# A change to a kernel

A Trainium2 kernel in raw Bass. Each change is traced through the code before it is run; then its result is given, and at the end why.

## The inputs

From the reference program:

~~~python
D_MODEL = 1024
BATCH = 1
SEQ = 512
DEPTH = 2
GRID_W = 64
NA_HEADS = 8
NA_HEAD_DIM = 64
NA_WIN_ROWS = 8
NA_WIN_COLS = 16
MLA_HEADS = 8
MLA_Q_RANK = 256
MLA_KV_RANK = 128
MLA_NOPE_DIM = 64
MLA_ROPE_DIM = 32
MLA_V_DIM = 64
ROPE_THETA = 10000.0
D_FF = 4 * D_MODEL
Q_BLOCK = 128
NORM_EPS = 1e-6
NA_WIDTH = NA_HEADS * NA_HEAD_DIM
MLA_WIDTH = MLA_HEADS * MLA_V_DIM
IN_SIZES = (NA_WIDTH, NA_WIDTH, NA_WIDTH, MLA_Q_RANK, MLA_KV_RANK, MLA_ROPE_DIM, 2 * D_MODEL)
IN_COLS = sum(IN_SIZES)
RPB_ROWS = 2 * NA_WIN_ROWS - 1
RPB_COLS = 2 * NA_WIN_COLS - 1
DEPTH_2 = 1
HEAD_DIM = 64
MIX_WIDTH = D_MODEL
GROUP_WIDTH = MIX_WIDTH // 4
CONV_WIDTH = 3
POOL_WINDOWS = (2, 4, 8, 16)
POOL_GROUP = GROUP_WIDTH // len(POOL_WINDOWS)
DSA_HEADS = GROUP_WIDTH // HEAD_DIM
IDX_HEADS = 8
IDX_DIM = 64
DSA_TOPK_MAX = 256
MOBA_HEADS = GROUP_WIDTH // HEAD_DIM
MOBA_BLOCK = 256
MOBA_TOPB_MAX = 3
REL_BUCKETS = 32
REL_MAX_DIST = 128
N_ATTN_HEADS = DSA_HEADS + MOBA_HEADS
def setup_inputs(seed=0):
    out = dict(first_inputs(seed))
    for name, value in second_inputs(seed + 1).items():
        if name != "x":
            out[name + "_2"] = value
    return out
def setup_inputs(seed=0):
    import zlib
    import numpy as np
    out = dict(_drawn_inputs(seed))
    spreads = {}
    factors = {'b_gate': 8.0,
     'rpb': 7.759,
     'g_q': 8.0,
     'g_kv': 3.471,
     'pool_scale_2': 3.005,
     'g_ple_2': 23.337}
    for name, (base, spread) in spreads.items():
        noise = np.random.default_rng([zlib.crc32(name.encode()), seed]).standard_normal(out[name].shape)
        drawn = base * np.exp(spread * noise) if base else spread * noise
        out[name] = __import__('jax').numpy.asarray(drawn.astype(out[name].dtype))
    for name, factor in factors.items():
        out[name] = (out[name] * factor).astype(out[name].dtype)
    return out
~~~

## The kernel

This version passes the check below. Parts that the changes do not touch are left out, as marked.

~~~python
from collections import Counter
from contextlib import ExitStack, contextmanager
import numpy as np
import concourse.bass as bass
from concourse import mybir
F32 = mybir.dt.float32
F32R = mybir.dt.float32r
I32 = mybir.dt.int32
ALU = mybir.AluOpType
ACT = mybir.ActivationFunctionType
AX = mybir.AxisListType
P = 128
D = 1024
S = 512
KT = D // P
TT = S // P
DEPTH = 2
CH = 2048
NEG = -1.0e30
TAKEN = -3.0e38
EPS = 1e-6
ROWS, COLS = 8, 64
NAH = MLAH = 8
HD = 64
C_Q, C_K, C_V, C_CQ, C_CKV, C_UQ, C_UKV = 0, 2, 4, 6, 7, 8, 9
C_GNA, C_BNA, C_GMLA, C_BMLA, C_OUT, C_FF = 10, 14, 16, 20, 22, 26
FFJ = 4
C_LAYER = C_FF + 8 * FFJ
C2_IX, C2_Z, C2_V, C2_OUT, C2_GU, C2_DOWN, C2_PG, C2_PP, C2_END = 0, 3, 11, 13, 17, 39, 55, 59, 60
H2T = 22
N_CHUNK = DEPTH * C_LAYER + C2_END
ADA_PRO = 4
ADA_LAY = 4
V_GMIX, V_GMLP, V_BG, V_GQ, V_GKV, NV1 = 0, 8, 16, 32, 34, 35
W_GF, W_PRE, W_PS, W_CW, W_MPOST, W_FPRE, W_FPOST, W_PLE, NV2 = 0, 8, 16, 18, 24, 32, 40, 48, 56
M_SHA, M_SCA, M_GA, M_SHM, M_SCM, M_GM = (NV1 + 8 * i for i in range(6))
class View:
    def __init__(self, eng, made, per, entered):
        self.eng, self.made, self.per, self.entered = eng, made, per, entered
        self.n = Counter()
        self.p = Counter()
        self.l = None
        self.j = None
        self.last = False
    def value(self, name, n):
        prologue, layer, ff = self.per.get(name, (0, 0, 0))
        if self.l is not None:
            n = self.l * (layer + FFJ * ff) + (prologue + n)
        if self.j is not None:
            n = n + self.j * ff
        return n
    def next(self, name, k=1, unit=1):
        self.n[name] += k * unit
        return self.value(name, self.n[name])
    def count(self, name, k):
        return self.value(name, self.n[name] + k)
    def skip(self, name, k=1):
        self.n[name] += k
    def own(self, name):
        return self.value(name, self.p[name])
    def tick(self, name, unit=1):
        frame = 0 if self.l is None else 3 if self.last else 2 if self.j is not None else 1
        self.made[name][frame] += unit
        self.p[name] += unit
        return unit
    @contextmanager
    def layers(self):
        self.n, self.p = Counter(), Counter()
        with self.eng.Fori(0, DEPTH) as l:
            self.l = l
            yield
        self.enter_block2()
    def enter_block2(self):
        self.n, self.p = Counter(), Counter()
        self.l = DEPTH
        self.last = True
    @contextmanager
    def ff(self):
        n0, p0 = Counter(self.n), Counter(self.p)
        self.eng.sem_inc(self.entered)
        with self.eng.Fori(0, FFJ) as j:
            self.j = j
            yield
        self.j = None
        self.n, self.p = n0, p0
        for name, (_, _, ff) in self.per.items():
            self.n[name] += FFJ * ff
            self.p[name] += FFJ * ff
SIGNALS = """
x_in consts_in pos_in c_sig ang_ready sin_done pool_step x_added add_ready vec_ready lin_full lin_out sq_ready sq_used
std_ready scaled_ready hi_ready act_ready x_ready vodd_in bias_in s_full max_ready exp_done
p_ready pt_full pt_copied pv_done o_copied permuted rope_done osplit_hi osplit_ready merged_ready
square_ready small2_in rel_ready rel_out wide_in ix_full ix_relu ix_used ya_ready pool_d o_hi
prod_ready p_in dve_chain fin_out sum_step ada2_used acc_ready vec2_ready half_used bias_step
""".split()
def build(nc, per, a, out):
    made = {n: [0, 0, 0, 0] for n in SIGNALS}
    with ExitStack() as ctx:
        def sem(name):
            return ctx.enter_context(nc.semaphore(name))
# ... lines 101 to 110 left out
        lin_full = sem("lin_full")
# ... lines 112 to 145 left out
        prod_ready = sem("prod_ready")
        p_in = sem("p_in")
        dve_chain = sem("dve_chain")
        fin_out = sem("fin_out")
# ... lines 150 to 152 left out
        ada2_landed = [sem(f"ada2_landed{k}") for k in range(2)]
        ada_used = sem("ada_used")
        ada_sum = sem("ada_sum")
        ada_full = sem("ada_full")
        ada_taken = sem("ada_taken")
        cact_ready = sem("cact_ready")
        sum_step = sem("sum_step")
        ada2_used = sem("ada2_used")
        acc_ready = sem("acc_ready")
        vec2_ready = sem("vec2_ready")
        bias_step = sem("bias_step")
        half_used = sem("half_used")
        w_hi = sem("w_hi")
        w_split = sem("w_split")
        mlp_entered = sem("mlp_entered")
        top = [nc.sbuf_base + (-nc.sbuf_base) % 64]
        def fixed(name, shape, dt=F32):
            t = nc.alloc_sbuf_tensor_at(name, [P] + shape, dt, offset=top[0])
            top[0] += (4 * int(np.prod(shape)) + 31) // 32 * 32
            return t
        x = fixed("x", [KT, S])
        act_hi = fixed("act_hi", [KT, S], F32R)
# ... lines 175 to 194 left out
        cact = fixed("cact", [KT])
# ... lines 196 to 204 left out
        def at(name, kb, shape, dt=F32):
            off = arena0 + int(kb * 1024)
            assert off + 4 * int(np.prod(shape)) <= arena_end, (name, kb, arena0, arena_end)
            return nc.alloc_sbuf_tensor_at(name, [P] + shape, dt, offset=off)
        ada = at("ada", 0, [KT, D])
        acc = at("acc", 62, [2, D])
# ... lines 211 to 218 left out
        o_na = at("o_na", 0, [4, S])
        o_mla = at("o_mla", 8, [4, S])
        QT = at("QT", 16, [4, S])
# ... lines 222 to 226 left out
        p_sb = at("p_sb", 64, [4, S])
        pt_sb = at("pt_sb", 72, [2, S])
        s_sb = at("s_sb", 76, [2, S])
        ada2 = at("ada2", 80, [2, D])
        acc_na = at("acc_na", 8, [D])
        acc_mla = at("acc_mla", 56, [D])
# ... lines 233 to 278 left out
        ps = ctx.enter_context(nc.psum_tensor("ps", [P, 8, 512], F32))
        B_S, B_T, B_O, B_N = 2, 4, 6, 7
        relscr = nc.dram_tensor("relscr", (8, 640), F32).ap()
        def backward(t, o, n):
            a0 = t[:]
            return bass.AP(tensor=a0.tensor, offset=a0.offset + o, ap=[list(a0.ap[0]), [-1, n]])
        na_units, mla_units, b2_units = [], [], []
# ... lines 286 to 312 left out
        def rpb_rows(l, h):
            o = a["rpb_rev"][bass.ds(l, 1), h]
            return bass.AP(tensor=o.tensor, offset=o.offset + 33, ap=[[1, 16], [48, 8], [1, 384]])
        def rel_wide(h):
            return bass.AP(tensor=relscr.tensor, offset=640 * h, ap=[[1, P], [1, S]])
# ... lines 318 to 343 left out
        def _(pool):
            v = View(pool, made, per, mlp_entered)
            gp = nc.gpsimd
            def step(ins):
                ins.then_inc(pool_step, v.tick("pool_step"))
                pool.wait_ge(pool_step, v.own("pool_step"))
            def split_lo(k, n):
                pool.wait_ge(w_hi, n)
                gp.tensor_tensor(wlo[:, k, :], raw[:, k, :], whi[:, k, :].bitcast(F32),
                                 ALU.subtract).then_inc(w_split, 1)
            def split_pairs(first, last):
                with pool.Fori(first // 2, last // 2) as i:
                    for k in range(2):
                        split_lo(k, 2 * i + (k + 1))
            def add_to_x():
                for t in range(KT):
                    pool.wait_ge(add_ready, v.next("add_ready"))
                    gp.tensor_tensor(x[:, t, :], x[:, t, :], tmp[:, t % 2, :],
                                     ALU.add).then_inc(x_added, v.tick("x_added"))
            pool.wait_ge(pos_in, v.next("pos_in", 1, 16))
            pool.wait_ge(consts_in, v.next("consts_in", 8, 16))
            step(gp.tensor_copy(kk[:, 0, :].rearrange("p (c r) -> p c r", r=ROWS),
                                posi[:].rearrange("p (r c) -> p c r", r=ROWS)))
# ... lines 367 to 377 left out
                step(gp.tensor_scalar(prod[:], kk[:], c, None, ALU.mult))
                step(gp.tensor_tensor(ang[:], ang[:], prod[:], ALU.subtract))
            step(gp.tensor_scalar(ang[:, 1, :], ang[:, 1, :], float(np.pi / 2), None, ALU.add))
            step(gp.tensor_scalar(ang[:], ang[:], -3.1415925, 3.1415925, ALU.max, ALU.min))
            gp.tensor_scalar(ang[:, 0, :], ang[:, 0, :], invf[:, 1:2], None,
                             ALU.mult).then_inc(ang_ready, v.tick("ang_ready"))
            v.enter_block2()
            first = DEPTH * C_LAYER
            mixed, fed = first + C2_GU + 2, first + C2_PG + 2
            split_pairs(0, mixed - 1)
            split_lo(0, mixed)
            add_to_x()
            split_lo(1, mixed + 1)
            split_pairs(mixed + 1, fed - 1)
            split_lo(0, fed)
            add_to_x()
# ... lines 394 to 396 left out
        def _(act):
            v = View(act, made, per, mlp_entered)
            sc = nc.scalar
            def split_hi(c):
                k = c % 2
                if v.l is None:
                    n = 16 * (c // 2 + 1)
                else:
                    if v.last and c >= C2_END:
                        return
                    n = v.l * (8 * C_LAYER) + 16 * (c // 2 + 1)
                    if v.j is not None:
                        n = n + v.j * 64
                act.wait_ge(raw_landed[k], n)
                sc.activation(whi[:, k, :], raw[:, k, :], ACT.Copy).then_inc(w_hi, 1)
            def evac(i, dst, func=ACT.Copy, rows=slice(0, P), cols=S, **kw):
                act.wait_ge(lin_full, v.next("lin_full"))
                sc.activation(dst, ps[rows, i % 2, 0:cols], func, **kw).then_inc(lin_out, v.tick("lin_out"))
                act.wait_ge(lin_out, v.own("lin_out"))
                v.skip("lin_out")
            def square(t, src):
                if t >= 2:
                    act.wait_ge(sum_step, v.next("sum_step"))
                sc.activation(sq[:, t % 2, :], src, ACT.Square).then_inc(sq_ready, v.tick("sq_ready"))
                if t == KT - 1:
                    act.wait_ge(sum_step, v.next("sum_step", 2))
            def norm(n_tiles, dim, src=None, hi=None, shift=None):
                for t in range(n_tiles if src else 0):
                    if t >= 2:
                        act.wait_ge(sq_used, v.next("sq_used"))
                    sc.activation(sq[:, t % 2, :], src(t), ACT.Square).then_inc(sq_ready, v.tick("sq_ready"))
                act.wait_ge(sq_used, v.next("sq_used", min(2, n_tiles) if src else 1))
                sc.activation(std[:], ps[:, B_N, :], ACT.Sqrt, bias=eps[:, 0:1],
                              scale=1.0 / dim).then_inc(std_ready, v.tick("std_ready"))
                act.wait_ge(std_ready, v.own("std_ready"))
                for t in range(n_tiles if hi else 0):
                    act.wait_ge(scaled_ready, v.next("scaled_ready"))
                    if shift is None:
                        ins = sc.activation(hi(t), tmp[:, t % 2, :], ACT.Copy)
                    else:
                        ins = sc.activation(hi(t), tmp[:, t % 2, :], ACT.Identity, bias=shift(t))
                    ins.then_inc(hi_ready, v.tick("hi_ready"))
            def load_ada(h):
                act.dma_start(ada2[:, h % 2, :],
                              a["w_ada"][bass.ds(v.l * (KT * ADA_LAY) + (KT * ADA_PRO + h), 1)]
                              .rearrange("o p f -> (o p) f")).then_inc(ada2_landed[h % 2], 16)
            def attend(units, p, pt, sb, n=0, ada0=None):
                for i in range(len(units) + 4):
                    if i < len(units):
                        w = units[i]["n"]
                        biased = units[i]["bias"] is not None
                        act.wait_ge(max_ready, v.count("max_ready", i + 1))
                        src = sb[:, i % 2, 0:w] if biased else ps[:, B_S + i % 2, 0:w]
                        sc.activation(p[:, i % 4, 0:w], src, ACT.Exp, bias=nmax[:, i % 4, :],
                                      scale=-1.0 if biased else 1.0,
                                      accum_out=rsum[:, i % 4, :]).then_inc(exp_done, v.tick("exp_done"))
                    u = i - 3
                    if 0 <= u < len(units):
                        w = units[u]["n"]
                        act.wait_ge(pt_full, v.count("pt_full", u + 1))
                        if u >= 2:
                            act.wait_ge(pv_done, v.count("pv_done", u - 1))
                        sc.activation(pt[:, u % 2, 0:w], ps[:, B_T + u % 2, 0:w],
                                      ACT.Copy).then_inc(pt_copied, v.tick("pt_copied"))
                    u = i - 4
                    if units is b2_units and u >= 0 and u % 8 == 7:
                        act.wait_ge(pv_done, v.count("pv_done", u + 1))
                        sc.activation(act_hi[:, (6, 7, 4, 5)[u // 8], :], ps[:, B_O, :],
                                      ACT.Copy).then_inc(o_hi, v.tick("o_hi"))
                    if ada0 is not None and i % 2 and i < len(units):
                        h = ada0 + i // 2
                        act.wait_ge(ada2_used, v.next("ada2_used"))
                        if h + 2 < KT * ADA_LAY:
                            load_ada(h + 2)
                    if ada0 is not None and i in (17, len(units) + 3):
                        w = (ada0 // KT) + (i > 17)
                        evac(n + (i > 17), modraw[:, 8 * w:8 * w + 8], cols=8)
                act.wait_ge(pt_copied, v.own("pt_copied"))
                v.skip("max_ready", len(units))
                v.skip("pt_full", len(units))
                v.skip("pv_done", len(units))
                act.wait_ge(o_copied, v.next("o_copied", len(units) // 8))
            act.wait_ge(consts_in, v.next("consts_in", 8, 16))
            sc.activation(csig[:], cT[:], ACT.Sigmoid).then_inc(c_sig, v.tick("c_sig"))
# ... lines 481 to 490 left out
            with v.layers():
# ... lines 492 to 507 left out
                        evac(n, Ve[:, t, 256 * (c - C_V):256 * (c - C_V) + 256], cols=256)
                        n += 1
                    split_hi(c + 2)
                for o in range(3):
                    act.dma_start(Vo[0:64, o, :], Ve[64:128, o, :]).then_inc(vodd_in, v.tick("vodd_in", 16))
                    act.dma_start(Vo[64:128, o, :], Ve[0:64, o + 1, :]).then_inc(vodd_in, v.tick("vodd_in", 16))
                attend(na_units, p_sb, pt_sb, s_sb, n, 0)
                n += 2
                for i in range(4):
                    if i == 2:
                        norm(2, 256, src=lambda t: craw[:, t, :], hi=lambda t: cn_hi[:, t, :])
                    if i < 3:
                        evac(n, craw[:, i, :])
# ... lines 521 to 526 left out
                for t in range(4):
                    act.wait_ge(lin_full, v.next("lin_full"))
                    b = ps[:, n % 2, :]
                    sc.activation(qT[0:64, 2 * t, :], b[0:64, :], ACT.Copy, scale=96 ** -0.5)
                    sc.activation(qT[0:64, 2 * t + 1, :], b[64:128, :], ACT.Copy,
                                           scale=96 ** -0.5).then_inc(lin_out, v.tick("lin_out"))
                    act.wait_ge(lin_out, v.own("lin_out"))
                    v.skip("lin_out")
# ... lines 535 to 540 left out
                for t in range(4):
                    act.wait_ge(lin_full, v.next("lin_full"))
                    b = ps[:, n % 2, :]
                    sc.activation(kT[0:64, 2 * t, :], b[0:64, :], ACT.Copy)
                    sc.activation(kT[0:64, 2 * t + 1, :], b[64:128, :], ACT.Copy).then_inc(lin_out, v.tick("lin_out"))
                    act.wait_ge(lin_out, v.own("lin_out"))
                    v.skip("lin_out")
                    n += 1
                for t in range(TT):
                    evac(n, Vm[:, t, :])
                    n += 1
                split_hi(C_UKV + 2)
                act.wait_ge(rope_done, v.next("rope_done"))
                attend(mla_units, p_sb, pt_sb, s_sb, n, KT * ADA_LAY // 2)
                n += 2
                for br in range(2):
                    for t in range(4):
                        sc.activation(os_hi[:, t, :], (o_na, o_mla)[br][:, t, :], ACT.Copy).then_inc(osplit_hi, v.tick("osplit_hi"))
                        act.wait_ge(osplit_hi, v.own("osplit_hi"))
                    for c in range(4):
# ... lines 561 to 575 left out
                for t in range(KT):
                    sc.activation(act_hi[:, t, :], merged[:, t, :], ACT.Copy).then_inc(hi_ready, v.tick("hi_ready"))
                    act.wait_ge(hi_ready, v.own("hi_ready"))
                def residual(n, c0, gate):
                    for t in range(KT + 1):
                        if t < KT:
                            evac(n + t, ybuf[:, t % 2, :], scale=cur[:, gate + t:gate + t + 1])
                            if t % 2:
                                split_hi(c0 + t // 2 + 2)
                        if t:
                            act.wait_ge(x_ready, v.next("x_ready"))
                            square(t - 1, x[:, t - 1, :])
                act.wait_ge(vec2_ready, v.next("vec2_ready"))
                residual(n, C_OUT, M_GA)
                n += KT
                norm(KT, D, hi=lambda t: act_hi[:, t, :],
                     shift=lambda t: cur[:, M_SHM + t:M_SHM + t + 1])
                with v.ff():
                    for c in range(4):
                        for i in range(2):
                            t = 2 * c + i
                            evac(n + t, rel_u[:, t % 2, :], ACT.Relu)
                            if t:
                                act.wait_ge(square_ready, v.next("square_ready"))
                                sc.activation(hid_hi[:, t - 1, :], squ[:, (t - 1) % 2, :],
                                                       ACT.Copy).then_inc(hi_ready, v.tick("hi_ready"))
                                act.wait_ge(hi_ready, v.own("hi_ready"))
                        split_hi(C_FF + c + 2)
                    act.wait_ge(square_ready, v.next("square_ready"))
                    sc.activation(hid_hi[:, 7, :], squ[:, 1, :], ACT.Copy).then_inc(hi_ready, v.tick("hi_ready"))
                    act.wait_ge(hi_ready, v.own("hi_ready"))
                    residual(n + KT, C_FF + 4, M_GM)
# ... lines 608 to 612 left out
            for t in range(KT):
                act.wait_ge(scaled_ready, v.next("scaled_ready"))
                sc.activation(x[:, t, :].rearrange("p (r c) -> p r c", r=ROWS),
                                       tmp[:, t % 2, :].rearrange("p (c r) -> p r c", r=ROWS),
                                       ACT.Copy).then_inc(permuted, v.tick("permuted"))
                act.wait_ge(permuted, v.own("permuted"))
            for t in range(KT):
                square(t, x[:, t, :])
            act.wait_ge(rel_ready, v.next("rel_ready"))
            act.wait_ge(lin_full, v.next("lin_full"))
            sc.activation(relrow[0:8, P - 1:P - 1 + S], ps[0:8, 0, :], ACT.Copy).then_inc(lin_out, v.tick("lin_out"))
            act.wait_ge(lin_out, v.own("lin_out"))
            act.wait_ge(lin_out, v.next("lin_out"))
            act.dma_start(relscr[:, 0:P - 1 + S], relrow[0:8, 0:P - 1 + S]).then_inc(rel_out, v.tick("rel_out", 16))
            act.wait_ge(rel_out, v.next("rel_out", 1, 16))
            for h in range(8):
                act.dma_start(wide[:, h, :], rel_wide(h)).then_inc(wide_in, v.tick("wide_in", 16))
            norm(KT, D, hi=lambda t: act_hi[:, t, :])
            n = 1
            for c in range(2):
                for i in range(2):
                    evac(n, iq[:, 2 * c + i, :])
                    n += 1
                split_hi(c + 2)
            act.wait_ge(lin_full, v.next("lin_full"))
            b = ps[:, n % 2, :]
            sc.activation(ik[0:64, :], b[0:64, :], ACT.Copy)
            sc.activation(ik[64:P, :], b[0:64, :], ACT.Copy)
            sc.activation(iwT[0:8, :], b[64:72, :], ACT.Copy,
                          scale=8 ** -0.5 * 64 ** -0.5).then_inc(lin_out, v.tick("lin_out"))
            act.wait_ge(lin_out, v.own("lin_out"))
            v.skip("lin_out")
            n += 1
            split_hi(C2_Z + 1)
            def index_relu(m):
                t = m // 8 + 1
                act.wait_ge(ix_full, v.next("ix_full"))
                if m >= 2:
                    act.wait_ge(ix_used, v.next("ix_used"))
                sc.activation(ixr[:, m % 2, 0:P * (t + 1)], ps[:, B_S + m % 2, 0:P * (t + 1)],
                              ACT.Relu).then_inc(ix_relu, v.tick("ix_relu"))
# ... lines 654 to 678 left out
            def added():
                for t in range(KT):
                    act.wait_ge(x_added, v.next("x_added"))
                    square(t, x[:, t, :])
                norm(KT, D, hi=lambda t: act_hi[:, t, :])
# ... lines 684 to 740 left out
        def _(dve):
            v = View(dve, made, per, mlp_entered)
            ve = nc.vector
            def chain(ins):
                ins.then_inc(dve_chain, v.tick("dve_chain"))
                dve.wait_ge(dve_chain, v.own("dve_chain"))
            def low(dst, src, hi, done):
                ve.tensor_tensor(dst, src, hi.bitcast(F32), ALU.subtract).then_inc(sems[done], v.tick(done))
                dve.wait_ge(sems[done], v.own(done))
            def norm(n_tiles, src, scale, hi, lo, shift=None):
                dve.wait_ge(std_ready, v.next("std_ready"))
                chain(ve.reciprocal(rstd[:], std[:]))
                for t in range(n_tiles + 1):
                    if t < n_tiles:
                        ve.scalar_tensor_tensor(tmp[:, t % 2, :], src(t), scale(t), rstd[:],
                                                         ALU.mult, ALU.mult).then_inc(scaled_ready, v.tick("scaled_ready"))
                        dve.wait_ge(scaled_ready, v.own("scaled_ready"))
                    if t:
                        dve.wait_ge(hi_ready, v.next("hi_ready"))
                        h = hi(t - 1).bitcast(F32)
                        if shift is None:
                            ins = ve.tensor_tensor(lo(t - 1), tmp[:, (t - 1) % 2, :], h, ALU.subtract)
                        else:
                            ins = ve.scalar_tensor_tensor(lo(t - 1), tmp[:, (t - 1) % 2, :],
                                                          shift(t - 1), h, ALU.add, ALU.subtract)
                        ins.then_inc(act_ready, v.tick("act_ready"))
                        dve.wait_ge(act_ready, v.own("act_ready"))
            def add_square(t):
                dve.wait_ge(sq_ready, v.next("sq_ready"))
                if t == 0:
                    ins = ve.tensor_copy(ssum[:], sq[:, 0, :])
                else:
                    ins = ve.tensor_tensor(ssum[:], ssum[:], sq[:, t % 2, :], ALU.add)
                ins.then_inc(sum_step, v.tick("sum_step"))
                dve.wait_ge(sum_step, v.own("sum_step"))
            def norm_add(src, w0):
                dve.wait_ge(std_ready, v.next("std_ready"))
# ... lines 778 to 789 left out
            def topk_round(m):
                t = m // 16 + 1
                s0, n = (0, 256, 640)[t - 1], P * (t + 1)
                sc = selm[:, s0:s0 + n]
                if m % 16 == 0:
                    chain(ve.tensor_tensor(sc[:, n - P:n], sc[:, n - P:n], caus[:], ALU.add))
                chain(ve.max(top8[:], sc))
                chain(ve.match_replace(sc, top8[:], sc, TAKEN))
                if m % 16 == 15:
                    chain(ve.tensor_scalar(sc, sc, TAKEN, NEG, ALU.not_equal, ALU.mult))
            def bias_tables(h):
                a0 = relt[:]
                for k in range(3):
                    o = 16 - 8 * k
                    ins = ve.tensor_tensor(
                        comb[:, h % 2, k, :].rearrange("p (j i) -> p j i", i=ROWS),
                        bass.AP(tensor=a0.tensor, offset=a0.offset + 384 * h + 383 - o,
                                ap=[list(a0.ap[0]), [-1, 32], [-48, 8]]), namask[:, k, :].rearrange("p (j i) -> p j i", i=ROWS),
                        ALU.add)
                chain(ins)
            def modulation(summed, h):
                k = h % KT
                dve.wait_ge(ada2_landed[h % 2], v.l * (8 * KT * ADA_LAY) + 16 * (h // 2 + 1))
                if k == 0:
                    if h % (2 * KT):
                        dve.wait_ge(lin_full, v.next("lin_full"))
                    ins = ve.tensor_scalar(summed[:], ada2[:, h % 2, :], cact[:, 0:1], None, ALU.mult)
                else:
                    ins = ve.scalar_tensor_tensor(summed[:], ada2[:, h % 2, :], cact[:, k:k + 1],
                                                  summed[:], ALU.mult, ALU.add)
                ins.then_inc(ada2_used, v.tick("ada2_used"))
                dve.wait_ge(ada2_used, v.own("ada2_used"))
                if k == KT - 1:
                    dve.sem_inc(acc_ready, v.tick("acc_ready"))
            def attend(units, p, sb, obuf, summed=None, h0=0):
                for i in range(len(units) + 4):
                    if i < len(units):
                        u = units[i]
                        n = u["n"]
                        if units is na_units and i % TT == 0:
                            bias_tables(u["head"])
                        dve.wait_ge(s_full, v.count("s_full", i + 1))
                        src = ps[:, B_S + i % 2, 0:n]
                        if u["sel"] is not None:
                            chain(ve.tensor_tensor(sb[:, i % 2, 0:n], src, u["sel"], ALU.add))
                            src = sb[:, i % 2, 0:n]
                        if u["bias"] is not None:
                            dve.sem_inc(bias_step, v.tick("bias_step"))
                            ins = ve.tensor_tensor_reduce(
                                out=sb[:, i % 2, 0:n], in0=src, in1=u["bias"], scale=-1.0,
                                scalar=-TAKEN, op0=ALU.add, op1=ALU.min, accum_out=nmax[:, i % 4, :])
                        else:
                            ins = ve.tensor_reduce(nmax[:, i % 4, :], src, AX.X, ALU.max, negate=True)
                        ins.then_inc(max_ready, v.tick("max_ready"))
                    if summed is not None and i % 2 == 0 and i < len(units):
                        modulation(summed, h0 + i // 2)
                    w = i - 2
                    if 0 <= w < len(units):
                        n = units[w]["n"]
                        dve.wait_ge(exp_done, v.count("exp_done", w + 1))
                        chain(ve.reciprocal(rinv[:, w % 4, :], rsum[:, w % 4, :]))
                        ve.tensor_scalar(p[:, w % 4, 0:n], p[:, w % 4, 0:n], rinv[:, w % 4, :], None,
                                         ALU.mult).then_inc(p_ready, v.tick("p_ready"))
                    w = i - 4
                    if w >= 0 and w % 8 == 7:
                        dve.wait_ge(pv_done, v.count("pv_done", w + 1))
                        if units is b2_units:
                            dve.wait_ge(o_hi, v.next("o_hi"))
                            t = (6, 7, 4, 5)[w // 8]
                            low(act_lo[:, t, :], ps[:, B_O, :], act_hi[:, t, :], "o_copied")
                        else:
                            ve.tensor_copy(obuf[:, w // 8, :], ps[:, B_O, :]).then_inc(
                                o_copied, v.tick("o_copied"))
                    if units is b2_units and i < 16:
                        topk_round(32 + i)
                dve.wait_ge(o_copied, v.own("o_copied"))
                v.skip("s_full", len(units))
                v.skip("exp_done", len(units))
                v.skip("pv_done", len(units))
            ve.memset(eps[:], EPS)
            dve.wait_ge(c_sig, v.next("c_sig"))
            ve.tensor_tensor(cact[:], cT[:], csig[:], ALU.mult).then_inc(cact_ready, 1)
            dve.wait_ge(cact_ready, 1)
            for t in range(KT):
                add_square(t)
            with dve.Fori(0, ADA_PRO // 2) as i:
# ... lines 876 to 889 left out
                ve.tensor_tensor(modf[:, bass.ds(16 * i, 16)], ps[:, B_N, 0:16],
                                 modf[:, bass.ds(16 * i, 16)], ALU.add).then_inc(ada_taken, 1)
            dve.wait_ge(ada_taken, ADA_PRO // 2)
            with v.layers():
# ... lines 894 to 900 left out
                dve.wait_ge(vec_ready, v.next("vec_ready"))
                norm(KT, lambda t: x[:, t, :], lambda t: scl[:, 0, t:t + 1],
                     lambda t: act_hi[:, t, :], lambda t: act_lo[:, t, :],
                     lambda t: cur[:, M_SHA + t:M_SHA + t + 1])
                dve.wait_ge(bias_in, v.next("bias_in", NAH, 16))
                v.skip("lin_out", 16)
                v.skip("lin_full", 16)
                attend(na_units, p_sb, s_sb, o_na, acc_na, 0)
                v.skip("lin_out", 2)
                dve.wait_ge(lin_out, v.next("lin_out", 2))
                norm(2, lambda t: craw[:, t, :], lambda t: cur[:, V_GQ + t:V_GQ + t + 1],
                     lambda t: cn_hi[:, t, :], lambda t: cn_lo[:, t, :])
                dve.wait_ge(lin_out, v.next("lin_out", 2))
                norm(1, lambda t: craw[:, 2 + t, :], lambda t: cur[:, V_GKV:V_GKV + 1],
# ... lines 915 to 929 left out
                                               ALU.add)
                    if w == 0:
                        chain(ins)
                ins.then_inc(rope_done, v.tick("rope_done"))
                dve.wait_ge(rope_done, v.own("rope_done"))
                v.skip("lin_out", 8)
                v.skip("lin_full", 1 + 4 + 8 + 8)
                attend(mla_units, p_sb, s_sb, o_mla, acc_mla, 2 * KT)
                dve.wait_ge(lin_out, v.next("lin_out", 2))
                chain(ve.tensor_tensor(modf[:, bass.ds(32 * v.l + 32, 32)], modraw[:],
                                       modf[:, bass.ds(32 * v.l + 32, 32)], ALU.add))
                chain(ve.tensor_copy(cur[:, NV1 + 16:NV1 + 48],
                                     mod[:, bass.ds(v.l, 1), 16:48].rearrange("p o m -> p (o m)")))
                ve.scalar_tensor_tensor(scl[:, 1, :], cur[:, M_SCM:M_SCM + 8], 1.0,
                                        cur[:, V_GMLP:V_GMLP + 8], ALU.add,
                                        ALU.mult).then_inc(vec2_ready, v.tick("vec2_ready"))
                dve.wait_ge(vec2_ready, v.own("vec2_ready"))
                for br in range(2):
                    o = (o_na, o_mla)[br]
# ... lines 949 to 968 left out
                def residual():
                    for t in range(KT + 1):
                        if t < KT:
                            dve.wait_ge(lin_out, v.next("lin_out"))
                            ve.tensor_tensor(x[:, t, :], x[:, t, :], ybuf[:, t % 2, :],
                                             ALU.add).then_inc(x_ready, v.tick("x_ready"))
                            dve.wait_ge(x_ready, v.own("x_ready"))
                        if t:
                            add_square(t - 1)
# ... lines 978 to 1011 left out
            def convolution(t):
                cw = lambda k: vec2[:, W_CW + 2 * k + t:W_CW + 2 * k + t + 1]
                chain(ve.tensor_tensor(ct[:, 0, :], zc[:, t, :], zc[:, 2 + t, :], ALU.mult))
                chain(ve.tensor_scalar(ct[:, 1, :], ct[:, 0, :], cw(2), None, ALU.mult))
                for k in (1, 0):
                    d = 2 - k
                    chain(ve.scalar_tensor_tensor(ct[:, 1, d:S], ct[:, 0, 0:S - d], cw(k),
                                                  ct[:, 1, d:S], ALU.mult, ALU.add))
                ve.tensor_tensor(zc[:, t, :], ct[:, 1, :], zc[:, 4 + t, :],
                                 ALU.mult).then_inc(ya_ready, v.tick("ya_ready"))
                dve.wait_ge(ya_ready, v.own("ya_ready"))
# ... lines 1023 to 1073 left out
                ve.tensor_tensor(tmp[:, c % 2, :], tmp[:, c % 2, :], sq[:, 1, :], ALU.mult).then_inc(prod_ready, v.tick("prod_ready"))
# ... lines 1075 to 1094 left out
        def _(pe):
            v = View(pe, made, per, mlp_entered)
            te = nc.tensor
            def bank(n):
                if v.n["lin_out"] >= 1:
                    pe.wait_ge(lin_out, v.count("lin_out", -1))
                v.skip("lin_out")
                return ps[:, n % 2, :]
            def chunk(c):
                n = v.l * C_LAYER + (c + 1)
                if v.j is not None:
                    n = n + v.j * 8
                pe.wait_ge(w_split, n)
                return whi[:, c % 2, :], wlo[:, c % 2, :]
            def three(out, w, a, start, stop, swap=False):
                (wh, wl), (ah, al) = w, a
                if swap:
                    (wh, wl), (ah, al) = a, w
                te.matmul(out, wh, ah, start=start, stop=False)
                te.matmul(out, wh, al, start=False, stop=False)
                return te.matmul(out, wl, ah, start=False, stop=stop)
            def linear(n, c, tiles, kts, cols, src, wait=None, after=None, between=None):
                wh, wl = chunk(c)
                def part(b, i, k):
                    o = k * cols + P * i
                    return three(b, (wh[:, o:o + P], wl[:, o:o + P]), src(k), k == 0, k == kts - 1)
# ... lines 1121 to 1137 left out
                for i in range(tiles):
# ... lines 1139 to 1141 left out
                    for k in range(kts):
                        if i == 0 and wait is not None:
                            pe.wait_ge(sems[wait], v.next(wait))
                        ins = part(b, i, k)
                    ins.then_inc(lin_full, v.tick("lin_full"))
                    if after:
                        after()
                return n + tiles
            def by_token(n, c, kts, cols, src, width, after=None):
                wh, wl = chunk(c)
                for t in range(TT):
                    b = bank(n + t)
                    for k in range(kts):
                        o = k * cols + (cols - width)
                        ah, al = src(k)
                        ins = three(b[:, 0:width], (wh[:, o:o + width], wl[:, o:o + width]),
                                    (ah[:, P * t:P * t + P], al[:, P * t:P * t + P]),
                                    k == 0, k == kts - 1, swap=True)
                    ins.then_inc(lin_full, v.tick("lin_full"))
                    if after:
                        after()
                return n + TT
            def norm(n_tiles):
                for t in range(n_tiles):
                    pe.wait_ge(sq_ready, v.next("sq_ready"))
                    te.matmul(ps[:, B_N, :], ones[:], sq[:, t % 2, :], start=(t == 0),
                              stop=(t == n_tiles - 1)).then_inc(sq_used, v.tick("sq_used"))
            def norm_x(steps=KT):
                pe.wait_ge(sum_step, v.next("sum_step", steps))
                v.skip("sq_ready", steps)
                te.matmul(ps[:, B_N, :], ones[:], ssum[:], start=True,
                          stop=True).then_inc(sq_used, v.tick("sq_used"))
            def attend(units, p, pt, n=0, acc=None):
                for i in range(len(units) + 4):
                    if i < len(units):
                        u = units[i]
                        if i >= 2:
                            pe.wait_ge(exp_done, v.count("exp_done", i - 1))
                        te.matmul(ps[:, B_S + i % 2, 0:u["n"]], u["q"], u["k"], start=True,
                                  stop=True).then_inc(s_full, v.tick("s_full"))
                    if acc is not None and i in (15, len(units) + 2):
                        w = i > 15
                        b = bank(n + w)
                        pe.wait_ge(acc_ready, v.next("acc_ready"))
                        for k in range(KT):
                            ins = te.matmul(b[:, k:k + 1], acc[:, P * k:P * k + P], ones[:, 0:1],
                                            start=True, stop=True)
                        ins.then_inc(lin_full, v.tick("lin_full"))
                    w = i - 3
                    if 0 <= w < len(units):
                        pe.wait_ge(p_ready, v.count("p_ready", w + 1))
                        if w >= 2:
                            pe.wait_ge(pt_copied, v.count("pt_copied", w - 1))
                        for b_ in range(units[w]["n"] // P):
                            ins = te.transpose(ps[:, B_T + w % 2, P * b_:P * b_ + P],
                                               p[:, w % 4, P * b_:P * b_ + P], ident[:])
                        ins.then_inc(pt_full, v.tick("pt_full"))
                    w = i - 4
                    if w >= 0:
                        u = units[w]
                        if w % 8 == 0 and w:
                            pe.wait_ge(o_copied, v.count("o_copied", w // 8))
                        pe.wait_ge(pt_copied, v.count("pt_copied", w + 1))
                        r = 64 * (u["head"] % 2)
                        o = ps[r:r + 64, B_O, P * u["t"]:P * u["t"] + P]
                        nb = u["n"] // P
                        for b_ in range(nb):
                            ins = te.matmul(o, u["v"][b_], pt[:, w % 2, P * b_:P * b_ + P],
                                            start=(b_ == 0), stop=(b_ == nb - 1))
                        ins.then_inc(pv_done, v.tick("pv_done"))
                for name in ("exp_done", "p_ready", "pt_copied"):
                    v.skip(name, len(units))
                pe.wait_ge(o_copied, v.next("o_copied", len(units) // 8))
            pe.wait_ge(consts_in, v.next("consts_in", 8, 16))
            pe.wait_ge(x_in, v.next("x_in", TT, 16))
# ... lines 1217 to 1283 left out
            def index_product():
                m = next(index)
                t, hh = m // 8 + 1, m % 8
                r = slice(64 * (hh % 2), 64 * (hh % 2) + 64)
                if m >= 2:
                    pe.wait_ge(ix_relu, v.next("ix_relu"))
                te.matmul(ps[:, B_S + m % 2, 0:P * (t + 1)], iq[r, hh // 2, P * t:P * t + P],
                          ik[r, 0:P * (t + 1)], start=True, stop=True).then_inc(ix_full, v.tick("ix_full"))
# ... lines 1292 to 1384 left out
def chunks(w, cols):
    k, n = w.shape
    c = w.reshape(k // P, P, n // cols, cols).transpose(2, 1, 0, 3).reshape(n // cols, P, -1)
    return np.pad(c, ((0, 0), (0, 0), (0, CH - c.shape[2])))
def columns(v):
    return v.reshape(-1, P).T
def kernel(**inputs):
# ... lines 1392 to 1448 left out
    for final in (False, True):
        nc = bacc.Bacc("TRN2", target_bir_lowering=False, num_devices=1)
        aps = {k: nc.dram_tensor("in_" + k, v.shape, mybir.dt.from_np(v.dtype), kind="ExternalInput").ap()
               for k, v in arrays.items()}
        out = nc.dram_tensor("out", (1, S, D), F32, kind="ExternalOutput").ap()
# ... lines 1454 to 1457 left out
def chunks_down(w):
    c = w.reshape(2, 11, P, KT, P).transpose(3, 0, 2, 1, 4).reshape(2 * KT, P, 11 * P)
    return np.pad(c, ((0, 0), (0, 0), (0, CH - 11 * P)))
~~~

## The check

Each version is built for the chip and then run in the instruction-level simulator with its race detector on. The run must end, and the outputs must be finite and agree with the reference within bounds. A version can fail by a data race, a semaphore race, a deadlock, NaN or inf, wrong values, a read of memory that it has not written, or a refusal by the build. The simulator fills memory that was never written with NaN and refuses most reads of bytes that still belong to an earlier tile.

## Change 1, to the kernel above

~~~diff
--- before.py
+++ after.py
@@ -91,7 +91,7 @@
 std_ready scaled_ready hi_ready act_ready x_ready vodd_in bias_in s_full max_ready exp_done
 p_ready pt_full pt_copied pv_done o_copied permuted rope_done osplit_hi osplit_ready merged_ready
 square_ready small2_in rel_ready rel_out wide_in ix_full ix_relu ix_used ya_ready pool_d o_hi
-prod_ready p_in dve_chain fin_out sum_step ada2_used acc_ready vec2_ready half_used bias_step
+prod_ready p_in dve_chain fin_out sum_step ada2_used acc_ready ada2_scaled vec2_ready half_used bias_step
 """.split()
 def build(nc, per, a, out):
     made = {n: [0, 0, 0, 0] for n in SIGNALS}
@@ -157,6 +157,7 @@
         ada_taken = sem("ada_taken")
         cact_ready = sem("cact_ready")
         sum_step = sem("sum_step")
+        ada2_scaled = sem("ada2_scaled")
         ada2_used = sem("ada2_used")
         acc_ready = sem("acc_ready")
         vec2_ready = sem("vec2_ready")
@@ -381,10 +382,30 @@
             step(gp.tensor_scalar(ang[:], ang[:], -3.1415925, 3.1415925, ALU.max, ALU.min))
             gp.tensor_scalar(ang[:, 0, :], ang[:, 0, :], invf[:, 1:2], None,
                              ALU.mult).then_inc(ang_ready, v.tick("ang_ready"))
-            v.enter_block2()
+            def modulation(acc):
+                for h in range(2 * KT):
+                    if h % KT == 0:
+                        v.skip("ada2_scaled")
+                        continue
+                    pool.wait_ge(ada2_scaled, v.next("ada2_scaled"))
+                    gp.tensor_tensor(acc[:], acc[:], ada2[:, h % 2, :],
+                                     ALU.add).then_inc(ada2_used, v.tick("ada2_used"))
+                    pool.wait_ge(ada2_used, v.own("ada2_used"))
+                    if h % KT == KT - 1:
+                        pool.sem_inc(acc_ready, v.tick("acc_ready"))
+            before, between = C_CQ + 2, C_UKV + 3
+            with v.layers():
+                for c in range(before):
+                    split_lo(c % 2, v.l * C_LAYER + (c + 1))
+                modulation(acc_na)
+                for c in range(before, between):
+                    split_lo(c % 2, v.l * C_LAYER + (c + 1))
+                modulation(acc_mla)
+                for c in range(between, C_LAYER):
+                    split_lo(c % 2, v.l * C_LAYER + (c + 1))
             first = DEPTH * C_LAYER
             mixed, fed = first + C2_GU + 2, first + C2_PG + 2
-            split_pairs(0, mixed - 1)
+            split_pairs(first, mixed - 1)
             split_lo(0, mixed)
             add_to_x()
             split_lo(1, mixed + 1)
@@ -440,7 +461,7 @@
                 act.dma_start(ada2[:, h % 2, :],
                               a["w_ada"][bass.ds(v.l * (KT * ADA_LAY) + (KT * ADA_PRO + h), 1)]
                               .rearrange("o p f -> (o p) f")).then_inc(ada2_landed[h % 2], 16)
-            def attend(units, p, pt, sb, n=0, ada0=None):
+            def attend(units, p, pt, sb, n=0, ada0=None, acc=None):
                 for i in range(len(units) + 4):
                     if i < len(units):
                         w = units[i]["n"]
@@ -463,14 +484,24 @@
                         act.wait_ge(pv_done, v.count("pv_done", u + 1))
                         sc.activation(act_hi[:, (6, 7, 4, 5)[u // 8], :], ps[:, B_O, :],
                                       ACT.Copy).then_inc(o_hi, v.tick("o_hi"))
-                    if ada0 is not None and i % 2 and i < len(units):
-                        h = ada0 + i // 2
-                        act.wait_ge(ada2_used, v.next("ada2_used"))
-                        if h + 2 < KT * ADA_LAY:
-                            load_ada(h + 2)
                     if ada0 is not None and i in (17, len(units) + 3):
                         w = (ada0 // KT) + (i > 17)
                         evac(n + (i > 17), modraw[:, 8 * w:8 * w + 8], cols=8)
+                        act.wait_ge(ada2_used, v.next("ada2_used"))
+                        if w < 3:
+                            load_ada(KT * w + KT + 1)
+                    if ada0 is not None and i % 2 and i < len(units):
+                        h, k = ada0 + i // 2, (i // 2) % KT
+                        act.wait_ge(ada2_landed[h % 2], v.l * (8 * KT * ADA_LAY) + 16 * (h // 2 + 1))
+                        sc.activation(acc[:] if k == 0 else ada2[:, h % 2, :], ada2[:, h % 2, :],
+                                      ACT.Copy, scale=cact[:, k:k + 1]).then_inc(
+                                          ada2_scaled, v.tick("ada2_scaled"))
+                        if k > 1:
+                            act.wait_ge(ada2_used, v.next("ada2_used"))
+                        elif k == 1:
+                            act.wait_ge(ada2_scaled, v.value("ada2_scaled", v.p["ada2_scaled"] - 1))
+                        if k and h + 1 < KT * ADA_LAY:
+                            load_ada(h + 1)
                 act.wait_ge(pt_copied, v.own("pt_copied"))
                 v.skip("max_ready", len(units))
                 v.skip("pt_full", len(units))
@@ -511,7 +542,7 @@
                 for o in range(3):
                     act.dma_start(Vo[0:64, o, :], Ve[64:128, o, :]).then_inc(vodd_in, v.tick("vodd_in", 16))
                     act.dma_start(Vo[64:128, o, :], Ve[0:64, o + 1, :]).then_inc(vodd_in, v.tick("vodd_in", 16))
-                attend(na_units, p_sb, pt_sb, s_sb, n, 0)
+                attend(na_units, p_sb, pt_sb, s_sb, n, 0, acc_na)
                 n += 2
                 for i in range(4):
                     if i == 2:
@@ -551,7 +582,7 @@
                     n += 1
                 split_hi(C_UKV + 2)
                 act.wait_ge(rope_done, v.next("rope_done"))
-                attend(mla_units, p_sb, pt_sb, s_sb, n, KT * ADA_LAY // 2)
+                attend(mla_units, p_sb, pt_sb, s_sb, n, KT * ADA_LAY // 2, acc_mla)
                 n += 2
                 for br in range(2):
                     for t in range(4):
@@ -623,11 +654,11 @@
             sc.activation(relrow[0:8, P - 1:P - 1 + S], ps[0:8, 0, :], ACT.Copy).then_inc(lin_out, v.tick("lin_out"))
             act.wait_ge(lin_out, v.own("lin_out"))
             act.wait_ge(lin_out, v.next("lin_out"))
+            norm(KT, D, hi=lambda t: act_hi[:, t, :])
             act.dma_start(relscr[:, 0:P - 1 + S], relrow[0:8, 0:P - 1 + S]).then_inc(rel_out, v.tick("rel_out", 16))
             act.wait_ge(rel_out, v.next("rel_out", 1, 16))
             for h in range(8):
                 act.dma_start(wide[:, h, :], rel_wide(h)).then_inc(wide_in, v.tick("wide_in", 16))
-            norm(KT, D, hi=lambda t: act_hi[:, t, :])
             n = 1
             for c in range(2):
                 for i in range(2):
@@ -807,21 +838,7 @@
                                 ap=[list(a0.ap[0]), [-1, 32], [-48, 8]]), namask[:, k, :].rearrange("p (j i) -> p j i", i=ROWS),
                         ALU.add)
                 chain(ins)
-            def modulation(summed, h):
-                k = h % KT
-                dve.wait_ge(ada2_landed[h % 2], v.l * (8 * KT * ADA_LAY) + 16 * (h // 2 + 1))
-                if k == 0:
-                    if h % (2 * KT):
-                        dve.wait_ge(lin_full, v.next("lin_full"))
-                    ins = ve.tensor_scalar(summed[:], ada2[:, h % 2, :], cact[:, 0:1], None, ALU.mult)
-                else:
-                    ins = ve.scalar_tensor_tensor(summed[:], ada2[:, h % 2, :], cact[:, k:k + 1],
-                                                  summed[:], ALU.mult, ALU.add)
-                ins.then_inc(ada2_used, v.tick("ada2_used"))
-                dve.wait_ge(ada2_used, v.own("ada2_used"))
-                if k == KT - 1:
-                    dve.sem_inc(acc_ready, v.tick("acc_ready"))
-            def attend(units, p, sb, obuf, summed=None, h0=0):
+            def attend(units, p, sb, obuf):
                 for i in range(len(units) + 4):
                     if i < len(units):
                         u = units[i]
@@ -841,8 +858,6 @@
                         else:
                             ins = ve.tensor_reduce(nmax[:, i % 4, :], src, AX.X, ALU.max, negate=True)
                         ins.then_inc(max_ready, v.tick("max_ready"))
-                    if summed is not None and i % 2 == 0 and i < len(units):
-                        modulation(summed, h0 + i // 2)
                     w = i - 2
                     if 0 <= w < len(units):
                         n = units[w]["n"]
@@ -904,8 +919,7 @@
                      lambda t: cur[:, M_SHA + t:M_SHA + t + 1])
                 dve.wait_ge(bias_in, v.next("bias_in", NAH, 16))
                 v.skip("lin_out", 16)
-                v.skip("lin_full", 16)
-                attend(na_units, p_sb, s_sb, o_na, acc_na, 0)
+                attend(na_units, p_sb, s_sb, o_na)
                 v.skip("lin_out", 2)
                 dve.wait_ge(lin_out, v.next("lin_out", 2))
                 norm(2, lambda t: craw[:, t, :], lambda t: cur[:, V_GQ + t:V_GQ + t + 1],
@@ -933,8 +947,7 @@
                 ins.then_inc(rope_done, v.tick("rope_done"))
                 dve.wait_ge(rope_done, v.own("rope_done"))
                 v.skip("lin_out", 8)
-                v.skip("lin_full", 1 + 4 + 8 + 8)
-                attend(mla_units, p_sb, s_sb, o_mla, acc_mla, 2 * KT)
+                attend(mla_units, p_sb, s_sb, o_mla)
                 dve.wait_ge(lin_out, v.next("lin_out", 2))
                 chain(ve.tensor_tensor(modf[:, bass.ds(32 * v.l + 32, 32)], modraw[:],
                                        modf[:, bass.ds(32 * v.l + 32, 32)], ALU.add))
@@ -1179,8 +1192,8 @@
                             pe.wait_ge(exp_done, v.count("exp_done", i - 1))
                         te.matmul(ps[:, B_S + i % 2, 0:u["n"]], u["q"], u["k"], start=True,
                                   stop=True).then_inc(s_full, v.tick("s_full"))
-                    if acc is not None and i in (15, len(units) + 2):
-                        w = i > 15
+                    if acc is not None and i in (16, len(units) + 2):
+                        w = i > 16
                         b = bank(n + w)
                         pe.wait_ge(acc_ready, v.next("acc_ready"))
                         for k in range(KT):
~~~

### Trace

1. The diff, hunk by hunk.
 - SIGNALS and `build`: new name and semaphore `ada2_scaled`.
 - Pool: `modulation(acc)` is added, `v.layers()` is entered, the layer chunks are split unrolled, and `split_pairs` starts at `first`.
 - ACT `attend`: `acc` parameter, a load after each evac with `w < 3`, scaling of `ada2` into `acc` or in place, new waits.
 - ACT calls pass `acc_na` and `acc_mla`.
 - ACT block 2: `norm` moves ahead of the `relscr` and `wide` DMAs.
 - DVE: `modulation`, its call and two `lin_full` skips are removed.
 - PE `attend`: first modulation matmul moves from i = 15 to i = 16.

2. Names and counts. `made` is built from SIGNALS, so `ada2_scaled` has an entry. ACT ticks it 32 times a layer. Pool ticks `ada2_used` 7 times per group of 8, so 28 a layer, and `acc_ready` 4 a layer. All are in frame 1, inside `layers()`. Each has one incrementing engine in the printed code. The prologue uses `ada_sum` and `ada_full`.

3. Does Pool read scaled data only? For h=0 it does `v.skip("ada2_scaled")`; for h=1 it waits for 2. ACT's tick 1 is `acc` = `ada2` slot 0 times `cact[:, 0:1]`, and tick 2 is the in-place scaling of slot 1. Both have completed at value 2, so `acc` and slot 1 are ready. In the middle: h=8 is skipped to 9, and h=9 waits for 10, ACT's tenth tick. For `acc_mla`: h=16 is skipped to 17, h=17 waits for 18. Last: h=31 waits for 32. The next layer's base is 32l.

4. Pool's accumulator is read back by the next add. `pool.wait_ge(ada2_used, v.own("ada2_used"))` sits between them, which is the completion wait the Trainium skill's GPSIMD page demands where needed. Both operands are SBUF, so Pool may access them.

5. Are the slots free when a load overwrites them? The old code loaded h+2 at h, so h=0 and h=1 are taken to be loaded before `attend`, in left-out lines.
 - i=1, h=0, k=0: no load.
 - i=3, h=1: the wait is `v.value("ada2_scaled", 2-1)` = 1, so the read of slot 0 has finished; load 2 goes to slot 0.
 - i=5, h=2: `ada2_used` 1 means Pool's add of h=1 is done; load 3 goes to slot 1.
 - i=15, h=7: `ada2_used` 6 means h=6 is done; load 8 goes to slot 0.
 - i=17: after the evac, `ada2_used` 7 means h=7 is done; w=0 and load 9 goes to slot 1. The scaling of h=8 follows in the same trip.
 - i=19, h=9: the wait is 10-1=9; load 10.
 - i=31, h=15: `ada2_used` 13, load 16 to slot 0. i=35: `ada2_used` 14, w=1, load 17 to slot 1.
 - Second attend: h=23 loads 24; i=17 has w=2 and loads 25; h=31 loads nothing; i=35 has w=3 and loads nothing.
 Every h from 2 to 31 is loaded once, and both slots are drained at the layer's end. That closes reuse in the next layer.

6. Landing waits. `ada2_landed[h % 2]` reaches 16 times 16 = 256 a layer, matching `8 * KT * ADA_LAY`. Load h+2 is issued only after ACT has waited for load h, so one DMA per semaphore is in flight. The DMA page's warning about two sharing one does not bite.

7. Can ACT's k=0 write `acc` under a reader? At h=8 the evac at i=17 comes first in the trip and waits `lin_full`, raised by PE's last modulation matmul, so PE has read `acc`. At h=0 `acc_na` shares 8 to 12 KB with `o_mla`. ACT at i=1 has waited for `max_ready` 2, from DVE, which wrote that same buffer itself at i=0 in the old code; ACT inherits DVE's orderings. Later `o_mla` writes by DVE follow its `lin_out` waits, which follow PE's and Pool's use of `acc_na`. `acc_mla` has the same chain: Pool, `acc_ready`, PE, `lin_full`, ACT, `lin_out`, DVE.

8. Is the new operand legal? `ACT.Copy` with a `[P, 1]` scale already occurs in `residual` through `scale=cur[:, gate + t:gate + t + 1]`. `cact` is written by DVE and closed by `cact_ready` before DVE can produce `max_ready`.

9. Could PE and ACT block each other? PE at i=16 issues s_full 17 and then waits `acc_ready`, which needs ACT's scaling at i=15. ACT at i=15 first needs `max_ready` 16 (PE's score 15, issued), `pt_full` 13 (PE i=15, w=12, done before i=16) and `pv_done` 11 (PE i=14). No cycle. With the old index 15 PE would have waited before the transposes of w=12, which ACT needs; moving to 16 removes that. ACT's evac at i=17 follows `max_ready` 18 from PE i=17, after the matmul. At the end PE waits at i=34 for h=15, scaled at ACT i=31, which needs `pt_full` 29 from PE i=31. ACT's evac is at i=35. Closed.

10. Could Pool block on a split? `before` = 6+2 = 8. Before the first attend ACT has run `split_hi` through c=5+2=7, so `w_hi` reaches 8. `between` = 9+3 = 12; before the second attend ACT has run `split_hi(C_UKV + 2)`, chunk 11, value 12. Neither attend has a split. After modulation PE's chunks 8 on are split as they come. The rest runs to 58, even, so c%2 keeps the slot parity across layers. Chunks 0 and 1 of the next layer get their `w_hi` from ff j=3 (26+24+9=59) and Pool takes them in the next trip.

11. Block 2: `first`=116, `mixed`=135, and `split_pairs(116, 134)` covers waits 117 to 134; `split_lo(0, 135)` follows. No chunk is skipped or repeated. `add_to_x` runs after `v.layers()` has called `enter_block2`, so its counters are as before.

12. DVE's lost `lin_full` waits protected its own write of `acc`, which is gone. The two skips fed only those waits in the printed layer code. A later DVE use of `lin_full` in left-out layer lines would shift by the removed count; none is printed, and `enter_block2` resets the counters.

13. Moved `norm` in block 2. It needs `sum_step`, PE's `B_N` matmul and DVE's `std_ready` partner. Would any of these wait for `wide_in` or `rel_out`? The DVE lines are partly left out; nothing printed makes its norm depend on the DMAs. `relrow` is complete before the move, since ACT waits for `rel_ready` and for `lin_out` ahead of it. ACT still waits for `rel_out` before it reads back from `relscr`, and before it writes `iq`. The `wide` loads start later only; consumers have `wide_in`.

14. Weighing. No fault is found. The riskiest new access is ACT's reload of an `ada2` slot beside Pool's add, closed by `act.wait_ge(ada2_used, v.next("ada2_used"))` and, at k=1, by the wait for the previous `ada2_scaled`. Residual doubt rests on the left-out DVE lines around the moved norm and `lin_full`. The forecast is that the version passes.

Verdict before the run: it passes the check (chance of passing: 84 in 100).

### Result

The version passed the check.

## Why change 1 passed

A near version deadlocked:

~~~text
DeadlockException: Deadlock detected!
simulate(): machine quiescent with 38 timeline(s) still parked — deadlock:
  Core 0: PE waits for PL, PL waits for ACT, ACT waits for PE.
  The program has branches, so an instruction said to be still to come may never run.
  Core 0: PE is stuck at I-7691 (Matmult, kernel.py:1201): acc_ready (Sem169) is 0 and must be >= 1. PL I
~~~

From that version to this one:

~~~diff
--- before.py
+++ after.py
@@ -488,4 +488,7 @@
                         w = (ada0 // KT) + (i > 17)
                         evac(n + (i > 17), modraw[:, 8 * w:8 * w + 8], cols=8)
+                        act.wait_ge(ada2_used, v.next("ada2_used"))
+                        if w < 3:
+                            load_ada(KT * w + KT + 1)
                     if ada0 is not None and i % 2 and i < len(units):
                         h, k = ada0 + i // 2, (i // 2) % KT
@@ -500,8 +503,4 @@
                         if k and h + 1 < KT * ADA_LAY:
                             load_ada(h + 1)
-                        if k == KT - 1:
-                            act.wait_ge(ada2_used, v.next("ada2_used"))
-                            if h + 2 < KT * ADA_LAY:
-                                load_ada(h + 2)
                 act.wait_ge(pt_copied, v.own("pt_copied"))
                 v.skip("max_ready", len(units))
@@ -1194,6 +1193,6 @@
                         te.matmul(ps[:, B_S + i % 2, 0:u["n"]], u["q"], u["k"], start=True,
                                   stop=True).then_inc(s_full, v.tick("s_full"))
-                    if acc is not None and i in (15, len(units) + 2):
-                        w = i > 15
+                    if acc is not None and i in (16, len(units) + 2):
+                        w = i > 16
                         b = bank(n + w)
                         pe.wait_ge(acc_ready, v.next("acc_ready"))
~~~

The riskiest place is the ring PE, Pool, ACT around the first modulation matmul. PE waits for `acc_ready`; Pool raises it only after adding h=7, which needs `ada2_scaled` 8; ACT gives that tick at its trip i=15. Earlier in that trip ACT waits `act.wait_ge(pt_full, v.count("pt_full", u + 1))`, with u=12, so 13. PE raises `pt_full` 13 in its own trip 15, after the modulation block.

The line that keeps it open is `if acc is not None and i in (16, len(units) + 2):`. With 16, PE has issued the transposes of w=12 before it waits, so ACT reaches h=7 and Pool finishes.

The near version had 15. Its message fits: `acc_ready` "is 0 and must be >= 1", PE waits for PL, PL for ACT, ACT for PE. The text is cut before ACT's wait; with PE stopped in trip 15 before its transposes, the code's order leaves `pt_full` 13 as the signal that ACT lacks. The other differing lines move an `ada2_used` wait that follows the scaling of h=7; Pool satisfies it without PE, so it is not an edge of the ring. The near version with only the index moved was not run.

The rule comes from the code: an engine's stream stops at an unmet wait, so a signal issued behind it cannot free it. The message fits it.

On a chip. No chip run of this version is shown, and a pass in the simulator leaves that open.

The trace in hindsight. Step 9 decided it: it recounted PE at 16 against ACT's needs at i=15 (`max_ready` 16, `pt_full` 13, `pv_done` 11) and named the fault of index 15, which the near version's run then showed. Step 5 took the first loads of h=0 and h=1 from left-out lines; step 7 leaned on the old code's order and left-out arena lines; steps 12 and 13 rested on left-out DVE lines. The pass settles those doubts for the simulator run only.

To carry over. When work moves to another engine inside a software-pipelined loop, list what that engine must wait for earlier in the same trip, and check that the consumer signals those items before it blocks on the result.
